# A change to a kernel

A Trainium2 kernel in raw Bass. Each change is traced through the code before it is run; then its result is given, and at the end why.

## The inputs

From the reference program:

~~~python
D_MODEL = 1024
BATCH = 1
SEQ = 1024
DEPTH = 1
CHUNK = 64
N_MEM = 256
EPS = 1e-6
GDN_HEADS = 4
GDN_DK = 128
GDN_DV = 128
CONV_K = 4
DSA_HEADS = 8
DSA_HD = 64
IDX_HEADS = 16
IDX_HD = 64
TOPK_MAX = 256
XA_HEADS = 4
XA_HD = 128
D_FF = ((8 * D_MODEL + 3 * 256 - 1) // (3 * 256)) * 256
GDN_KEY_DIM = GDN_HEADS * GDN_DK
GDN_VAL_DIM = GDN_HEADS * GDN_DV
GDN_CONV_CH = 2 * GDN_KEY_DIM + GDN_VAL_DIM
DSA_DIM = DSA_HEADS * DSA_HD
IDX_Q_DIM = IDX_HEADS * IDX_HD
IN_SPLITS = (GDN_CONV_CH, GDN_VAL_DIM, GDN_HEADS, GDN_HEADS,
             DSA_DIM, DSA_DIM, DSA_DIM, IDX_Q_DIM, IDX_HD, IDX_HEADS)
D_IN = GDN_CONV_CH + GDN_VAL_DIM + 2 * GDN_HEADS + 3 * DSA_DIM + IDX_Q_DIM + IDX_HD + IDX_HEADS
D_MIX = GDN_VAL_DIM + DSA_DIM
XA_DIM = XA_HEADS * XA_HD
kernel_name = "hybrid_gdn_dsa_memxattn_block"
_drawn_inputs = setup_inputs
def setup_inputs(seed: int = 0) -> dict:
    key = jax.random.key(seed)
    ks = jax.random.split(key, 24)
    f32 = jnp.float32
    def dense(k, fan_in, fan_out):
        return jax.random.normal(k, (DEPTH, fan_in, fan_out), f32) * fan_in ** -0.5
    def gain(k, n):
        return 1.0 + 0.02 * jax.random.normal(k, (DEPTH, n), f32)
    x = jax.random.normal(ks[0], (BATCH, SEQ, D_MODEL), f32)
    mem = jax.random.normal(ks[1], (BATCH, N_MEM, D_MODEL), f32)
    dt = jnp.exp(jax.random.uniform(ks[6], (DEPTH, GDN_HEADS), f32, np.log(1e-3), np.log(1e-1)))
    return {
        "x": x,
        "mem": mem,
        "g_mix": gain(ks[2], D_MODEL),
        "w_in": dense(ks[3], D_MODEL, D_IN),
        "conv_w": jax.random.normal(ks[4], (DEPTH, CONV_K, GDN_CONV_CH), f32) * CONV_K ** -0.5,
        "a_log": jnp.log(jax.random.uniform(ks[5], (DEPTH, GDN_HEADS), f32, 1.0, 16.0)),
        "dt_bias": dt + jnp.log(-jnp.expm1(-dt)),
        "g_gdn_out": gain(ks[7], GDN_DV),
        "g_q_dsa": gain(ks[8], DSA_HD),
        "g_k_dsa": gain(ks[9], DSA_HD),
        "w_out": dense(ks[10], D_MIX, D_MODEL),
        "g_xattn": gain(ks[11], D_MODEL),
        "g_mem": gain(ks[12], D_MODEL),
        "w_xq": dense(ks[13], D_MODEL, XA_DIM),
        "w_xkv": dense(ks[14], D_MODEL, 2 * XA_DIM),
        "g_xq": gain(ks[15], XA_HD),
        "g_xk": gain(ks[16], XA_HD),
        "w_xo": dense(ks[17], XA_DIM, D_MODEL),
        "g_ffn": gain(ks[18], D_MODEL),
        "w_gu": dense(ks[19], D_MODEL, 2 * D_FF),
        "w_down": dense(ks[20], D_FF, D_MODEL),
    }
def setup_inputs(seed=0):
    import zlib
    import numpy as np
    out = dict(_drawn_inputs(seed))
    spreads = {}
    factors = {'g_gdn_out': 6.555,
     'g_q_dsa': 8.0,
     'g_k_dsa': 8.0,
     'g_xattn': 8.0,
     'g_mem': 8.0,
     'g_xq': 8.0,
     'g_xk': 8.0,
     'g_ffn': 4.264}
    for name, (base, spread) in spreads.items():
        noise = np.random.default_rng([zlib.crc32(name.encode()), seed]).standard_normal(out[name].shape)
        drawn = base * np.exp(spread * noise) if base else spread * noise
        out[name] = __import__('jax').numpy.asarray(drawn.astype(out[name].dtype))
    for name, factor in factors.items():
        out[name] = (out[name] * factor).astype(out[name].dtype)
    return out
~~~

## The kernel

This version passes the check below. Parts that the changes do not touch are left out, as marked.

~~~python
from contextlib import ExitStack
import concourse.bass as bass
from concourse import mybir
F32 = mybir.dt.float32
F32R = mybir.dt.float32r
ALU = mybir.AluOpType
ACT = mybir.ActivationFunctionType
AX = mybir.AxisListType.X
P = 128
SEQ, D, N_MEM = 1024, 1024, 256
CHUNK = 64
KT = D // P
TT = SEQ // P
BANK = 512
HALVES = SEQ // BANK
EPS = 1e-6
GH, GD = 4, 128
SH, SD = 8, 64
# ... lines 19 to 34 left out
        self.sem, self.names, self.n = sem, list(names), 0
        self.at = {x: i + 1 for i, x in enumerate(self.names)}
    def value(self, name, rnd=0):
        return rnd * len(self.names) + self.at[name]
    def mark(self, ins, name, rnd=0):
        self.n += 1
        assert self.n == self.value(name, rnd), (name, rnd, self.n)
        ins.then_inc(self.sem, 1)
        return ins
    def wait(self, eng, name, rnd=0):
        eng.wait_ge(self.sem, self.value(name, rnd))
def chunks(n):
    return [(c, min(BANK, n - c)) for c in range(0, n, BANK)]
def build_layer(nc, x, mem, g_mix, w_in, conv_w, a_log, dt_bias, g_gdn_out, g_q_dsa, g_k_dsa, w_out,
                g_xattn, g_mem, w_xq, w_xkv, g_xq, g_xk, w_xo, g_ffn, w_gu, w_down, out):
    ctx = ExitStack()
    with ctx:
        base = (nc.sbuf_base + 63) // 64 * 64
        def at(name, shape, kb, dt=F32):
            return nc.alloc_sbuf_tensor_at(name, shape, dt, offset=base + int(kb * KB))
        def sem(name):
            return ctx.enter_context(nc.semaphore(name))
        def steps(name, names):
            return Steps(sem(name), names)
        ps = ctx.enter_context(nc.psum_tensor("ps", [P, 8, BANK], F32))
        z_dram = nc.dram_tensor("z_spill", (GH, P, SEQ), F32, kind="Internal").ap()
        kv_dram = nc.dram_tensor("kv_spill", (P, 2 * 4 * N_MEM), F32, kind="Internal").ap()
# ... lines 62 to 67 left out
        ident = small("ident", P)
# ... lines 69 to 84 left out
        sd = small("sd", 128)
        rs = small("rs", 128)
# ... lines 87 to 94 left out
        sm8 = small("sm8", 64)
        stage = small("stage", P)
        cols_t = small("cols_t", 56)
# ... lines 98 to 100 left out
        HS = at("HS", [P, 2, KT, SEQ], 56, F32R)
        X = at("X", [P, TT, D], 120)
# ... lines 103 to 126 left out
        S = at("S", [P, 2, BANK], 116)
# ... lines 128 to 136 left out
        yB = at("yB", [P, 4, SEQ], 152)
        vtok = at("vtok", [P, TT, BANK], 56)
        L = at("L", [P, 3, SEQ], 72)
        PT = at("PT", [P, 2, SEQ], 84)
        dtok = at("dtok", [P, BANK], 92)
        KW = at("KW", [P, 2, 1024], 168)
        M0 = at("M0", [P, 2, D], 176)
        MT = at("MT", [P, KT, N_MEM], 184)
        kr = at("kr", [P, 4, N_MEM], 194)
        vr = at("vr", [P, 4, N_MEM], 198)
        gM = at("gM", [P, D], 202)
        sqk = at("sqk", [P, 4, N_MEM], 176)
        kv0 = at("kv0", [P, 2, 4 * N_MEM], 140)
        kvX = at("kvX", [P, 2, 4 * N_MEM], 192)
        qX = at("qX", [P, 4, SEQ], 168)
        sqx = at("sqx", [P, 4, SEQ], 56)
        Pb = at("Pb", [P, 2, 4 * N_MEM], 72)
        PTx = at("PTx", [P, 4, 2, BANK], 104)
        AS = at("AS", [P, 2, 2, SEQ], 168, F32R)
        sil = at("sil", [P, SEQ], 184)
        prod = at("prod", [P, SEQ], 188)
        psf = ps[:, :, :].rearrange("p b c -> p (b c)")
        w_in0, w_out0, w_xq0, w_xkv0, w_xo0, w_gu0, w_dn0 = (
            a[0] for a in (w_in, w_out, w_xq, w_xkv, w_xo, w_gu, w_down))
        def cols_of(w, c, n=P):
            return w[:, bass.ds(c, n)].rearrange("(k p) c -> p k c", p=P)
        units = ["small"]
        units += [cols_of(w_in0, C_IQ + a * P) for a in range(8)]
        N_QKV = len(units)
        units += [cols_of(w_in0, C_QKV + a * P) for a in range(12)]
        N_Z = len(units)
# ... lines 168 to 171 left out
        N_KV = len(units)
        units += [cols_of(w_xq0, a * P) for a in range(4)]
        N_XO = len(units)
# ... lines 175 to 178 left out
        ups, pairs, freed = {}, {}, []
        for n in range(N_FF):
            if N_OUT <= n < N_KV or n >= N_XO:
                pairs.setdefault(n - (n - N_OUT) % 2 if n < N_KV else n - (n - N_XO) % 2, len(pairs))
                freed.append(("pair", len(pairs)))
            else:
                ups[n] = len(ups)
                freed.append(("up", len(ups)))
        UPS_FF, PAIRS_FF = len(ups), len(pairs)
# ... lines 188 to 197 left out
        up_freed = sem("up_freed")
# ... lines 199 to 214 left out
        class Norm:
            def __init__(self, tag, X, n, dst, ready, nb=4):
                self.X, self.n, self.dst, self.ready, self.nb = X, n, dst, ready, nb
                self.ss, self.sd, self.rs, self.xn, self.tr, self.hi, self.lo = (
                    sem(f"{tag}_{x}") for x in ("ss", "sd", "rs", "xn", "tr", "hi", "lo"))
# ... lines 220 to 225 left out
        def norm_act(act, m, after=None):
# ... lines 227 to 230 left out
            for t in range(m.n):
# ... lines 232 to 237 left out
                act.activation(sd[:, t:t + 1], ss[:, t:t + 1], ACT.Sqrt, bias=eps_t[:, 0:1],
                               scale=1.0 / D).then_inc(m.sd, 1)
# ... lines 240 to 249 left out
        def norm_dve_tile(dve, m, t, g_count):
            if t == 0:
                dve.wait_ge(gB_in, 16 * g_count)
            dve.wait_ge(m.sd, t + 1)
            dve.reciprocal(rs[:, t:t + 1], sd[:, t:t + 1]).then_inc(m.rs, 1)
            dve.wait_ge(m.rs, t + 1)
            if t >= 2:
                dve.wait_ge(m.tr, 2 * (t - 1))
            dve.scalar_tensor_tensor(xn[:, t % 2, :], m.X[:, t, :], rs[:, t:t + 1], gB[:, :],
                                     ALU.mult, ALU.mult).then_inc(m.xn, 1)
# ... lines 260 to 265 left out
        def norm_pe_tile(pe, m, t):
# ... lines 267 to 269 left out
            for j in range(2):
                for k in range(4):
                    mm = pe.transpose(ps[:, m.bank(t, j), k * P:(k + 1) * P],
                                      xn[:, t % 2, (4 * j + k) * P:(4 * j + k + 1) * P], ident[:, :])
# ... lines 274 to 277 left out
        def up_pe(pe, n, src, width, ncol=P, between=None):
            m = ups[n]
            pe.wait_ge(w_split, n + 1)
            if m >= 2:
                pe.wait_ge(up_freed, m - 1)
            for half, (c, w) in enumerate(chunks(width)):
                acc = ps[0:ncol, 2 * (m % 2) + half, 0:w]
                for k in range(KT):
                    hi, lo = (WS[:, n % RING, s, k * ncol:(k + 1) * ncol] for s in (0, 1))
                    pe.matmul(acc, lo, src[:, 0, k, c:c + w], start=(k == 0), stop=False)
                    pe.matmul(acc, hi, src[:, 1, k, c:c + w], start=False, stop=False)
                    mm = pe.matmul(acc, hi, src[:, 0, k, c:c + w], start=False, stop=(k == KT - 1))
                    if between and half * KT + k + 1 < HALVES * KT:
                        between(half * KT + k)
            mm.then_inc(unit_done, 1)
        def up_bank(n, half):
            return ps[:, 2 * (ups[n] % 2) + half, :]
        def down_pe(pe, slots, split, blk, lhs, ready, after=None):
# ... lines 296 to 340 left out
        norm1 = Norm("n1", X, TT, HS, lambda e, t: e.wait_ge(x_in[t // 2], 16), 2)
        nm_ss, nm_sd, nm_rs, nm_xn, nm_tr, nm_ev = (sem("nm_" + x) for x in ("ss", "sd", "rs", "xn", "tr", "ev"))
# ... lines 343 to 346 left out
        norm2 = Norm("n2", X, TT, HS, lambda e, t: e.wait_ge(down_add, 16 * 3 + 2 * t + 2), 2)
        norm3 = Norm("n3", X, TT, HS, lambda e, t: e.wait_ge(down_add, 16 * 5 + 2 * t + 2), 2)
        LV = range(1, 6)
        g0p = steps("g0_pe", ["stat", "sums"] + [f"bc{e}" for e in range(16)])
        g0a = steps("g0_act", ["beta", "abs", "exp", "ln", "ea"] + [f"sq{u}" for u in range(8)]
                    + ["sd", "ed", "erem", "last"])
        g0d = steps("g0_dve", ["z", "max", "sp", "g", "rs", "rq", "nbed"] + [f"n{e}" for e in range(16)])
        gp = steps("gdn_pe", ["k0", "k1", "v0", "v1", "GQ", "diff", "db0", "db1", "x0"]
                   + [f"{x}{s}" for s in LV for x in (("y", "zt", "z") if s < 5 else ("y", "zt"))] + ["w0", "w1"])
        gd = steps("gdn_dve", ["nk0", "kd0", "nk1", "kd1", "vb0", "vb1", "A1", "Q1", "qd0", "qd1", "TT0"]
                   + [f"{x}{s}" for s in LV for x in (("TT", "T") if s < 5 else ("TT",))])
        ga = steps("gdn_act", ["gA", "gQ", "e0", "e1"] + [f"y{s}" for s in LV] + ["w0", "w1"])
        gl = steps("gdn_pool", ["gM", "gU", "bM", "A", "Q", "X0", "T0"] + [f"X{s}" for s in LV])
        sp_, sd_ = steps("scan_pe", ["v", "s", "o"]), steps("scan_dve", ["S"])
        sa_, sl_ = steps("scan_act", ["vn", "ot"]), steps("scan_pool", ["Sl"])
        tp = steps("gpost_pe", [f"tr{i}" for i in range(TT)])
        T_ON = 6
        td = steps("gpost_dve", ["r0"] + [f"on0{h}" for h in range(4)] + ["r1"] + [f"on1{h}" for h in range(4)]
                   + [f"y{i}" for i in range(TT)])
        ta = steps("gpost_act", [f"q{t}" for t in range(T_ON)] + ["sd0"] + [f"q{t}" for t in range(T_ON, TT)] + ["sd1"])
        z_in = sem("z_in")
        qk_in = [sem(f"qk_in{i}") for i in range(3)]
        d0p = steps("d0_pe", [f"st{e}" for e in range(16)] + [f"bc{e}" for e in range(16)])
        d0a = steps("d0_act", [f"sq{e}" for e in range(16)] + ["sd"])
        d0d = steps("d0_dve", ["rs"] + [f"n{e}" for e in range(16)])
        q_odd, q_pad = sem("q_odd"), sem("q_pad")
        v_tr, v_ev = sem("v_tr"), sem("v_ev")
        lg, Lw, mx, ex, ptr, pte, pvs = (sem("dsa_" + x) for x in ("lg", "L", "max", "exp", "ptr", "pt", "pv"))
        heads = [(t, h) for t in range(TT) for h in range(SH)]
        ptc = [0]
        for t, h in heads:
            ptc.append(ptc[-1] + len(chunks((t + 1) * P)))
        drp, dnd, dtr, dyb = sem("dsa_r"), sem("dsa_norm"), sem("dsa_tr"), sem("dsa_y")
        hs_hi, hs_lo = sem("hs_hi"), sem("hs_lo")
        xr_in = sem("x_again")
# ... lines 382 to 390 stand in the diff
        out_sem = sem("out_stored")
        def bc(ap, shape):
            return ap.to_broadcast(shape)
        def unit_b(t, c0, n):
            return t[:, c0:c0 + n].unsqueeze(2)
        PREP = ["in", "gq", "mask", "decay", "x0"] + [f"{x}{s}" for s in LV for x in "yz"] + ["w"]
        def half_unit(e):
            u, half = e // 2, e % 2
            return u, (kD if u < 4 else qD)[:, u % 4, half * BANK:(half + 1) * BANK], half
        DSA_PARTS = {0: ("top", 0, 0), 1: ("top", 0, 0), 2: ("on", 0, 0), 3: ("sq", 0, 8), 4: ("sq", 8, 16),
                     5: ("sd", 0, 0), 6: ("bc", 0, 8), 7: ("bc", 8, 16)}
        def gdn_order(prep, scan_v, scan_s, dsa):
# ... lines 403 to 419 left out
        def _(sp):
            def load(n, view=None, split_at=None):
# ... lines 422 to 428 left out
                elif N_OUT <= n < N_KV or n >= N_XO:
# ... lines 430 to 479 left out
            for n in range(N_OUT + 2 * RING, N_KV + 2 * RING):
# ... lines 481 to 483 left out
            for n in range(N_KV + 2 * RING, N_FF):
# ... lines 485 to 500 left out
        def _(pool):
# ... lines 502 to 507 left out
            step(pool.memset(ident[:, :], 0.0))
            select(ident[:, :], [[-1, P]], 0, 1, ALU.not_equal, 1.0)
# ... lines 510 to 517 left out
            def split(n_split, slot, land, free, cols):
# ... lines 519 to 522 left out
                pool.tensor_tensor(hi, w, bc(zero1[:, 0:1], [P, cols]), ALU.add).then_inc(w_hi, 1)
# ... lines 524 to 541 left out
            for r in (0, CHUNK):
                rows = slice(r, r + CHUNK)
                for dst, src in ((Us, Ublk), (Ms, Mblk), (I64, ident)):
# ... lines 545 to 559 left out
            def mask_of(m):
                return bc(m.unsqueeze(1), [P, 8, CHUNK])
            def prep(b, part):
                B = b % 2
                if part == "in":
# ... lines 565 to 569 left out
                    for dst, by, m, name in ((gMU[:, 0, :], gdec, Ms, "gM"), (gMU[:, 1, :], gdec, Us, "gU"),
# ... lines 571 to 573 left out
                        gl.mark(pool.tensor_tensor(v8(dst), bc(by[:, 8 * b:8 * b + 8].unsqueeze(2), [P, 8, CHUNK]),
                                                   mask_of(m[:, :]), ALU.mult), name, b)
                elif part == "mask":
                    gd.wait(pool, "A1", b)
                    gl.wait(pool, "bM", b)
                    gl.mark(pool.tensor_tensor(Am[:, :], Am[:, :], Xm[:, :], ALU.mult), "A", b)
                    gd.wait(pool, "Q1", b)
                    gl.mark(pool.tensor_tensor(v8(QKm[:, B, :]), v8(QKm[:, B, :]), mask_of(Us[:, :]), ALU.mult), "Q", b)
                    gl.wait(pool, "A", b)
                    gl.mark(pool.tensor_tensor(v8(Xm[:, :]), v8(Am[:, :]), mask_of(Lev[:, 0:CHUNK]), ALU.mult), "X0", b)
                    gl.wait(pool, "X0", b)
                    gl.mark(pool.tensor_tensor(v8(Tm[:, :]), mask_of(I64[:, :]), v8(Xm[:, :]), ALU.subtract), "T0", b)
                elif part[0] == "z" or part == "decay":
# ... lines 587 to 593 left out
                    gl.mark(pool.tensor_tensor(v8(gam[:, s % 2, :]), v8(Am[:, :]),
                                               mask_of(Lev[:, s * CHUNK:(s + 1) * CHUNK]), ALU.mult), f"X{s}", b)
            def scan_s(c):
# ... lines 597 to 600 left out
                sl_.mark(pool.tensor_tensor(Sl[:, :].rearrange("p (h c) -> p h c", c=P),
                                            S[:, (c + 1) % 2, :].rearrange("p (h c) -> p h c", c=P),
                                            bc(lastb[:, l0:l0 + 4].unsqueeze(2), [P, 4, P]), ALU.mult), "Sl", c)
# ... lines 604 to 609 left out
                split_of(n)
            land0 = [have[i] for i in range(RING)]
            with pool.Fori(0, FFG) as g:
                for j in range(PER):
                    slot = (N_FF + j) % RING
                    if j == 0:
                        pool.wait_ge(down_out, g * 16 + 16 * (PAIRS_FF - 1))
                        free = (unit_done, g * 4 + UPS_FF)
                    elif j < RING:
                        free = (down_out, g * 16 + 16 * PAIRS_FF)
                    else:
                        free = (unit_done, g * 4 + (UPS_FF + j - RING + 1))
# ... lines 622 to 628 stand in the diff
            return t[:, c0:c0 + 32].rearrange("p (t h) -> p t h", h=4)
        def rows_of(c):
            r0 = CHUNK * (c % 2)
            return c // 4, slice(r0, r0 + CHUNK), r0, 4 * ((c % 4) // 2)
        @block.tensor
        def _(pe):
            pe.wait_ge(consts, 1)
            for t in range(2):
                pe.wait_ge(nm_xn, t + 1)
                for j in range(2):
                    for k in range(4):
                        mm = pe.transpose(ps[:, 4 + 2 * t + j, k * P:(k + 1) * P],
                                          xn[:, t, (4 * j + k) * P:(4 * j + k + 1) * P], ident[:, :])
                    mm.then_inc(nm_tr, 1)
            for a in range(8):
# ... lines 644 to 648 left out
                for k in range(KT):
                    mm = pe.matmul(ps[:, 4 + a % 4, 0:N_MEM], KW[:, a % 2, k * P:(k + 1) * P], MT[:, k, :],
# ... lines 651 to 653 left out
            up_pe(pe, 0, HS, SEQ, N_SMALL)
# ... lines 655 to 660 left out
            xkp.mark(mm, "stat")
            for mt in range(2):
                for a in range(4):
                    mm = pe.transpose(ps[:, 4 + mt, a * P:(a + 1) * P], vr[:, a, mt * P:(mt + 1) * P], ident[:, :])
                xkp.mark(mm, f"v{mt}")
            up_pe(pe, 1, HS, SEQ)
            xkd.wait(pe, "rs")
            for j in range(2):
                for q in range(4):
                    col = 4 * j + q
                    mm = pe.matmul(ps[:, 6 + j, q * P:(q + 1) * P], bc(rs[:, 64 + col:65 + col], [P, P]), ident[:, :],
                                   start=True, stop=True)
                xkp.mark(mm, f"bc{j}")
            xka.wait(pe, "v1")
            pe.wait_ge(small_ev, 2)
            for t in range(TT):
                mm = pe.transpose(ps[:, 4, t * 24:(t + 1) * 24], wT[0:24, t * P:(t + 1) * P], ident[0:24, 0:24])
            mm.then_inc(wba_tr, 1)
            pe.wait_ge(row_in, 16 * 10)
            pe.transpose(ps[:, 5, 0:53], stage[0:53, :], ident[0:53, 0:53]).then_inc(cols_ev, 1)
            up_pe(pe, 2, HS, SEQ)
# ... lines 682 to 684 left out
            for a in range(8):
# ... lines 686 to 699 left out
                up_pe(pe, a + 3, HS, SEQ, between=between)
            for n in range(11, N_OUT):
                up_pe(pe, n, HS, SEQ)
# ... lines 703 to 708 left out
            g0p.mark(mm, "stat")
# ... lines 710 to 715 left out
            for e in range(16):
# ... lines 717 to 719 left out
                for q in range(4):
                    col = u * TT + half * 4 + q
                    mm = pe.matmul(ps[:, e % 4, q * P:(q + 1) * P], bc(rs[:, col:col + 1], [P, P]), ident[:, :],
                                   start=True, stop=True)
                g0p.mark(mm, f"bc{e}")
            meet(0, pe)
            def per_unit(b, fn):
                for ul in range(8):
                    for par in range(2):
                        r = slice(CHUNK * par, CHUNK * par + CHUNK)
                        mm = fn(ul, par, r)
                return mm
            def prep(b, part):
                B = b % 2
                if part == "in":
# ... lines 735 to 737 left out
                    for src, b0 in ((4, 0), (8, 2)):
                        for tl in range(2):
                            tok = slice((2 * b + tl) * P, (2 * b + tl + 1) * P)
                            for h in range(4):
                                mm = pe.transpose(ps[:, b0 + tl, h * P:(h + 1) * P], QKV[:, src + h, tok], ident[:, :])
                            gp.mark(mm, ("k" if src == 4 else "v") + str(tl), b)
                elif part == "gq":
                    gd.wait(pe, "kd1", b)
                    def gq(bank, src):
                        def fn(ul, par, r):
                            c0 = (2 * b + ul // 4) * P + par * CHUNK
                            c = slice(c0, c0 + CHUNK)
# ... lines 750 to 758 left out
                elif part == "decay":
                    ga.wait(pe, "gQ", b)
                    for j in range(2):
                        for q in range(4):
                            col = 8 * b + 4 * j + q
                            mm = pe.matmul(ps[:, 2 + j, q * P:(q + 1) * P], bc(gdec[:, col:col + 1], [P, P]),
# ... lines 765 to 788 left out
                elif part == "w":
                    gd.wait(pe, "TT5", b)
                    for ul in range(8):
                        for par in range(2):
                            r = slice(CHUNK * par, CHUNK * par + CHUNK)
                            c = slice(ul * CHUNK, (ul + 1) * CHUNK)
# ... lines 795 to 837 left out
            def dsa(part, e0, e1):
                for e in range(e0, e1):
                    u, src, half = half_unit(e)
                    if part == "sq":
# ... lines 842 to 846 left out
                        d0p.mark(mm, f"st{e}")
                    elif part == "bc":
                        d0d.wait(pe, "rs")
                        if e >= 4:
                            d0d.wait(pe, f"n{e - 4}")
                        for q in range(4):
                            c = 2 * (u * TT + half * 4 + q)
                            for j in range(2):
                                mm = pe.matmul(ps[SD * j:SD * (j + 1), e % 4, q * P:(q + 1) * P],
                                               bc(rs[:, c + j:c + j + 1], [P, SD]), ident[:, :], start=True, stop=True)
                        d0p.mark(mm, f"bc{e}")
            gdn_order(prep, scan_v, scan_s, dsa)
            meet(0, pe)
            for t in range(TT):
                if t >= 2:
                    pe.wait_ge(v_ev, t - 1)
                for a in range(4):
                    mm = pe.transpose(ps[:, 6 + t % 2, a * P:(a + 1) * P], vraw[:, a, t * P:(t + 1) * P], ident[:, :])
                mm.then_inc(v_tr, 1)
            for t in range(TT):
# ... lines 867 to 869 left out
                for h in range(4):
                    mm = pe.transpose(ps[:, t % 4, h * P:(h + 1) * P], QKV[:, h, t * P:(t + 1) * P], ident[:, :])
# ... lines 872 to 881 left out
            def probs_tr(i):
                t, h = heads[i]
                pe.wait_ge(ex, i + 1)
                for k, (c, w) in enumerate(chunks((t + 1) * P)):
                    if ptc[i] + k >= 2:
                        pe.wait_ge(pte, ptc[i] + k - 1)
                    for q in range(w // P):
                        mm = pe.transpose(ps[:, 4 + (ptc[i] + k) % 2, q * P:(q + 1) * P],
                                          L[:, i % 3, c + q * P:c + (q + 1) * P], ident[:, :])
# ... lines 891 to 900 left out
            def out_tr(t):
                pe.wait_ge(dnd, t + 1)
                for a in range(4):
                    mm = pe.transpose(ps[:, 6 + t % 2, a * P:(a + 1) * P], dtok[:, a * P:(a + 1) * P], ident[:, :])
# ... lines 905 to 921 left out
                def after(r):
                    for t in ((), (0,), (1, 2), (3, 4))[r]:
                        norm_pe_tile(pe, m, t)
                return after
            def norm_after(m):
                for t in range(5, TT):
                    norm_pe_tile(pe, m, t)
                pe.wait_ge(m.lo, 2 * TT)
            for p in range(4):
                n = N_OUT + 2 * p
                down_pe(pe, [n % RING, (n + 1) % RING], n + 2, 16 * p if p else None,
# ... lines 933 to 957 stand in the diff
                    pe.wait_ge(xex, 4 * (t - 1))
                for h in range(4):
                    b0 = 2 * (t % 2) + h // 2
                    mm = pe.matmul(ps[:, b0, (h % 2) * N_MEM:(h % 2 + 1) * N_MEM], qX[:, h, t * P:(t + 1) * P],
# ... lines 962 to 970 stand in the diff
                        pe.wait_ge(xpte, 2 * (t - 1) + j + 1)
                    for q in range(4):
                        mm = pe.transpose(ps[:, 4 + j, q * P:(q + 1) * P],
                                          Pb[:, t % 2, (4 * j + q) * P:(4 * j + q + 1) * P], ident[:, :])
                    mm.then_inc(xptr, 1)
                if t % 4 == 3:
                    g = t // 4
                    pe.wait_ge(xpte, 2 * t + 2)
                    for h in range(4):
                        i = 4 * g + h
                        if i >= 2:
# ... lines 982 to 988 left out
            for p in range(2):
                n = N_XO + 2 * p
                down_pe(pe, [n % RING, (n + 1) % RING], n + 2, 16 * (4 + p),
                        lambda s, t: [HS[:, a, 2 * p + s, t * P:(t + 1) * P] for a in (0, 1)],
                        lambda s: None, norm_beside(norm3) if p else None)
            norm_after(norm3)
            with pe.Fori(0, FFG) as g:
                for j in range(4):
# ... lines 997 to 1002 left out
                    for half in range(HALVES):
                        c = slice(half * BANK, (half + 1) * BANK)
                        for k in range(KT):
                            hi, lo = (WS[:, slot, s, k * P:(k + 1) * P] for s in (0, 1))
                            pe.matmul(ps[:, b0 + half, :], lo, HS[:, 0, k, c], start=(k == 0), stop=False)
                            pe.matmul(ps[:, b0 + half, :], hi, HS[:, 1, k, c], start=False, stop=False)
                            mm = pe.matmul(ps[:, b0 + half, :], hi, HS[:, 0, k, c], start=False, stop=(k == KT - 1))
# ... lines 1010 to 1014 left out
        def _(act):
            def clink(ins):
                link("a", act, a_chain, ins)
            act.wait_ge(consts, 1)
            act.wait_ge(m_in, 16)
            for t in range(2):
                act.activation(junk[:, t, :], M0[:, t, :], ACT.Square, accum_out=ss[:, 64 + t:65 + t]).then_inc(nm_ss, 1)
                act.wait_ge(nm_ss, t + 1)
                act.activation(sd[:, 64 + t:65 + t], ss[:, 64 + t:65 + t], ACT.Sqrt, bias=eps_t[:, 0:1],
                               scale=1.0 / D).then_inc(nm_sd, 1)
# ... lines 1025 to 1032 left out
            def kv_act(a):
                act.wait_ge(kv_done, a + 1)
                act.activation((kr if a < 4 else vr)[:, a % 4, :], ps[:, 4 + a % 4, 0:N_MEM], ACT.Copy).then_inc(kv_ev, 1)
# ... lines 1036 to 1042 left out
            for half in range(HALVES):
                c = slice(half * BANK, (half + 1) * BANK)
# ... lines 1045 to 1048 left out
            xkp.wait(act, "stat")
            xka.mark(act.activation(sd[:, 64:72], ps[:, 6, 0:8], ACT.Sqrt, bias=eps_t[:, 0:1], scale=1.0 / GD), "sd")
# ... lines 1051 to 1053 left out
            def queries(a):
# ... lines 1055 to 1057 left out
                for half in range(HALVES):
                    for j in range(2):
                        r = slice(SD * j, SD * j + SD)
# ... lines 1061 to 1066 left out
            act.activation(wcol(0, IH), w4[:, :, 0:IH], ACT.Copy, scale=IH ** -0.5 * SD ** -0.5).then_inc(wba_ev, 1)
            act.activation(wcol(IH, 8), w4[:, :, IH:24], ACT.Copy).then_inc(wba_ev, 1)
            act.wait_ge(cols_ev, 1)
            act.activation(cols_t[:, 0:53], ps[:, 5, 0:53], ACT.Copy)
            act.activation(cols_t[:, 53:54], ps[:, 5, 49:50], ACT.Copy, scale=SD ** -0.5)
            act.activation(cols_t[:, 54:55], ps[:, 5, 51:52], ACT.Copy, scale=GD ** -0.5).then_inc(cols_sb, 1)
# ... lines 1073 to 1086 left out
            for u in range(12):
                n = N_QKV + u
                act.wait_ge(unit_done, ups[n] + 1)
# ... lines 1090 to 1092 left out
                act.activation(raw[:, u % 2, 3 + BANK:3 + SEQ], up_bank(n, 1), ACT.Copy).then_inc(up_freed, 1)
# ... lines 1094 to 1097 left out
            for v in range(16):
                n = N_Z + v
                act.wait_ge(unit_done, ups[n] + 1)
# ... lines 1101 to 1105 left out
                ins.then_inc(up_freed, 1)
                act.wait_ge(up_freed, ups[n] + 1)
# ... lines 1108 to 1115 left out
            g0a.mark(act.activation(gtmp[:, 32:64], gtmp[:, 32:64], ACT.Exp, scale=-1.0), "exp")
# ... lines 1117 to 1121 left out
            g0p.wait(act, "stat")
            g0a.mark(act.activation(sd[:, 0:64], ps[:, 4, 0:64], ACT.Sqrt, bias=eps_t[:, 0:1]), "sd")
# ... lines 1124 to 1128 left out
            def prep(b, part):
                B = b % 2
                if part == "gq":
# ... lines 1132 to 1135 left out
                    ga.mark(act.activation(gam[:, 1, :], ps[:, 3, :], ACT.Exp), "gQ", b)
# ... lines 1137 to 1159 left out
            def o_rms(i, t0, t1):
                ta.wait(act, f"q{t1 - 1}")
                ta.mark(act.activation(gtmp[:, 4 * t0:4 * t1], ss[:, 4 * t0:4 * t1], ACT.Sqrt, bias=eps_t[:, 0:1],
                                       scale=1.0 / GD), f"sd{i}")
            def dsa(part, e0, e1):
                if part == "on":
                    o_rms(0, 0, T_ON)
                elif part == "sq":
                    for e in range(e0, e1):
# ... lines 1169 to 1171 left out
                        if e >= 2:
                            d0p.wait(act, f"st{e - 2}")
                        d0a.mark(act.activation(sqh[:, e % 2, :], src, ACT.Square), f"sq{e}")
                elif part == "sd":
                    d0p.wait(act, "st15")
                    d0a.mark(act.activation(sd[:, 0:128], ps[:, 7, 0:128], ACT.Sqrt, bias=eps_t[:, 0:1],
                                            scale=1.0 / SD), "sd")
# ... lines 1179 to 1201 left out
            def exp_of(i):
# ... lines 1203 to 1207 left out
                act.activation(L[:, i % 3, 0:n], L[:, i % 3, 0:n], ACT.Exp, bias=sm8[:, i % 4:i % 4 + 1],
                               accum_out=sm8[:, 8 + 8 * (t % 2) + h:9 + 8 * (t % 2) + h]).then_inc(ex, 1)
# ... lines 1210 to 1224 left out
                pt_of(i)
                if heads[i][1] == 5 and heads[i][0]:
                    y_tile(heads[i][0] - 1)
            y_tile(TT - 1)
            meet(1, act)
            for k in range(KT):
                src = yA[:, k, :] if k < 4 else yB[:, k - 4, :]
                act.activation(HS[:, 0, k, :], src, ACT.Copy).then_inc(hs_hi, 1)
            norm_act(act, norm2)
            for u in range(4):
                n = N_KV + u
# ... lines 1236 to 1245 stand in the diff
                if t >= 2:
                    act.wait_ge(xptr, 2 * (t - 1))
# ... lines 1248 to 1253 stand in the diff
            for t in range(TT):
                if t + 1 < TT:
                    xprobs(t + 1)
                if t == 4:
                    act.wait_ge(xo_, 4)
                for j in range(2):
                    act.wait_ge(xptr, 2 * t + j + 1)
                    act.activation(PTx[:, 2 * j:2 * j + 2, :, (t % 4) * P:(t % 4 + 1) * P],
                                   ps[:, 4 + j, :].rearrange("p (h m c) -> p h m c", h=2, c=P), ACT.Copy).then_inc(xpte, 1)
                if t % 4 == 3:
                    for h in range(4):
                        i = t - 3 + h
                        act.wait_ge(xo_, i + 1)
                        act.activation(HS[:, 0, h, (t // 4) * BANK:(t // 4 + 1) * BANK], ps[:, 6 + i % 2, :],
# ... lines 1268 to 1271 left out
            with act.Fori(0, FFG) as g:
                for f in range(2):
                    act.wait_ge(unit_done, g * 4 + (UPS_FF + 2 * f + 1))
                    act.wait_ge(f_prod, g * 4 + (2 * f + 1))
                    for half in range(HALVES):
                        c = slice(half * BANK, (half + 1) * BANK)
                        act.activation(sil[:, c], ps[:, half, :], ACT.Silu).then_inc(f_sil, 1)
                    act.wait_ge(down_out, g * 16 + 16 * PAIRS_FF)
                    for half in range(HALVES):
                        c = slice(half * BANK, (half + 1) * BANK)
# ... lines 1282 to 1284 left out
        def _(dve):
            def clink(ins):
                link("d", dve, d_chain, ins)
            dve.wait_ge(gM_in, 16)
            for t in range(2):
                dve.wait_ge(nm_sd, t + 1)
                dve.reciprocal(rs[:, 64 + t:65 + t], sd[:, 64 + t:65 + t]).then_inc(nm_rs, 1)
                dve.wait_ge(nm_rs, t + 1)
                dve.scalar_tensor_tensor(xn[:, t, :], M0[:, t, :], rs[:, 64 + t:65 + t], gM[:, :],
                                         ALU.mult, ALU.mult).then_inc(nm_xn, 1)
            dve.wait_ge(nm_tr, 4)
            norm_dve(dve, norm1, 1)
            for half in range(HALVES):
                dve.wait_ge(small_ev, half + 1)
                c = slice(half * BANK, (half + 1) * BANK)
                for r in (0, SD):
                    ins = dve.tensor_tensor(kI[r:r + SD, 1, c], ps[0:SD, half, :], kI[0:SD, 0, c].bitcast(F32),
                                            ALU.subtract)
            ins.then_inc(up_freed, 1)
            def queries_lo(a):
                for half in range(HALVES):
                    c = slice(half * BANK, (half + 1) * BANK)
                    dve.wait_ge(qi_hi, 2 * a + half + 1)
                    for j in range(2):
                        r, o = slice(SD * j, SD * j + SD), slice(SD * (1 - j), SD * (2 - j))
                        ins = dve.tensor_tensor(qI[o, a % 2, j, c], up_bank(a + 1, half)[r, :],
                                                qI[r, a % 2, j, c].bitcast(F32), ALU.subtract)
                ins.then_inc(qi_lo, 1)
                dve.wait_ge(qi_lo, a + 1)
                dve.sem_inc(up_freed, 1)
            xka.wait(dve, "sd")
            xkd.mark(dve.reciprocal(rs[:, 64:72], sd[:, 64:72]), "rs")
# ... lines 1317 to 1326 stand in the diff
                acc = score[:, EOFF[t] + c:EOFF[t] + c + w]
                weight = wba[:, t * 24 + 2 * a + j:t * 24 + 2 * a + j + 1]
                dve.wait_ge(relu_out, e + 1)
                if e < PER_J:
                    dve.tensor_scalar(acc, relu[:, e % 3, 0:w], weight, None, ALU.mult).then_inc(acc_out, 1)
                else:
                    dve.wait_ge(acc_out, e + 1 - PER_J)
                    dve.scalar_tensor_tensor(acc, relu[:, e % 3, 0:w], weight, acc, ALU.mult,
                                             ALU.add).then_inc(acc_out, 1)
            dve.wait_ge(acc_out, len(entries))
            for t in range(TT):
                clink(dve.memset(score[0:CHUNK, EOFF[t + 1] - CHUNK:EOFF[t + 1]], TAKEN))
            clink(dve.memset(raw[:, 0, 0:3], 0.0))
            clink(dve.memset(raw[:, 1, 0:3], 0.0))
# ... lines 1341 to 1354 left out
            for u in range(12):
                dve.wait_ge(up_freed, ups[N_QKV + u] + 1)
# ... lines 1357 to 1359 left out
                clink(dve.tensor_scalar(y, r[:, 0:SEQ], tap(u, 0), None, ALU.mult))
                for k in range(1, 4):
                    ins = dve.scalar_tensor_tensor(y, r[:, k:k + SEQ], tap(u, k), y, ALU.mult, ALU.add)
                    if k < 3:
                        clink(ins)
# ... lines 1365 to 1369 left out
            g0d.mark(dve.tensor_tensor(th(gtmp), wcol(20, 4), bc(dtB[:, :].unsqueeze(1), [P, TT, 4]), ALU.add), "z")
# ... lines 1371 to 1377 left out
            g0d.mark(dve.scalar_tensor_tensor(th(gdec), th(gtmp, 64), -1.0, bc(alB[:, :].unsqueeze(1), [P, TT, 4]),
                                              ALU.mult, ALU.mult), "g")
            g0a.wait(dve, "sd")
            g0d.mark(dve.reciprocal(rs[:, 0:64], sd[:, 0:64]), "rs")
            g0d.wait(dve, "rs")
            g0d.mark(dve.tensor_scalar(rs[:, 0:32], rs[:, 0:32], GD ** -0.5, None, ALU.mult), "rq")
            g0a.wait(dve, "ed")
            g0d.mark(dve.scalar_tensor_tensor(nbed[:, :], gtmp[:, 96:128], -1.0, beta[:, :], ALU.mult, ALU.mult), "nbed")
            for e in range(16):
                u, c = e // 2, slice((e % 2) * BANK, (e % 2 + 1) * BANK)
                g0p.wait(dve, f"bc{e}")
                g0d.mark(dve.tensor_tensor(QKV[:, u, c], QKV[:, u, c], ps[:, e % 4, :], ALU.mult), f"n{e}")
            dve.wait_ge(consts, 2)
            clink(dve.scalar_tensor_tensor(negdist[:, :], negdist[:, :], -1.0, negdist[:, :], ALU.mult, ALU.min))
            clink(dve.memset(negdist[0:CHUNK, SEQ - CHUNK:SEQ], -BIG))
# ... lines 1393 to 1397 left out
            def prep(b, part):
                B = b % 2
                if part == "in":
# ... lines 1401 to 1404 left out
                    for tl in range(2):
                        sc = slice(8 * b + 4 * tl, 8 * b + 4 * tl + 4)
                        gp.wait(dve, f"k{tl}", b)
                        for dst, by, name in ((nkbd[:, tl * BANK:(tl + 1) * BANK], nbed, "nk"),
                                              (kdec[:, B, tl * BANK:(tl + 1) * BANK], erem, "kd")):
                            gd.mark(dve.tensor_tensor(v4(dst), v4(ps[:, tl, :]), bc(by[:, sc].unsqueeze(2), [P, 4, P]),
                                                      ALU.mult), f"{name}{tl}", b)
                    for tl in range(2):
                        sc = slice(8 * b + 4 * tl, 8 * b + 4 * tl + 4)
                        gp.wait(dve, f"v{tl}", b)
                        gd.mark(dve.tensor_tensor(v4(vb[:, B, tl * BANK:(tl + 1) * BANK]), v4(ps[:, 2 + tl, :]),
                                                  bc(beta[:, sc].unsqueeze(2), [P, 4, P]), ALU.mult), f"vb{tl}", b)
                elif part == "mask":
# ... lines 1418 to 1420 left out
                    gd.mark(dve.tensor_tensor(Am[:, :], ps[:, 0, :], gam[:, 0, :], ALU.mult), "A1", b)
                    ga.wait(dve, "gQ", b)
                    gd.mark(dve.tensor_tensor(QKm[:, B, :], ps[:, 1, :], gam[:, 1, :], ALU.mult), "Q1", b)
                elif part == "decay":
                    for j in range(2):
                        ga.wait(dve, f"e{j}", b)
                        tok = slice((2 * b + j) * P, (2 * b + j + 1) * P)
                        gd.mark(dve.tensor_tensor(v4(qdec[:, B, j * BANK:(j + 1) * BANK]), QKV[:, 0:4, tok],
                                                  v4(gam[:, j, :]), ALU.mult), f"qd{j}", b)
                elif part == "x0":
                    gp.wait(dve, "x0", b)
                    gd.mark(dve.tensor_tensor(v8(TTm[:, B, :]), bc(I64[:, :].unsqueeze(1), [P, 8, CHUNK]),
# ... lines 1433 to 1452 left out
                    sd_.mark(dve.tensor_tensor(new, Sl[:, :], ps[:, 6, :], ALU.add), "S", c)
                else:
                    sd_.mark(dve.tensor_copy(new, ps[:, 6, :]), "S", c)
            def scale_o(i, t0, t1):
                ta.wait(dve, f"sd{i}")
# ... lines 1458 to 1460 left out
                for h in range(4):
                    o = QKV[:, h, t0 * P:t1 * P].rearrange("p (t c) -> p t c", c=P)
                    td.mark(dve.tensor_tensor(o, o, bc(ro[:, :, h:h + 1], [P, t1 - t0, P]), ALU.mult), f"on{i}{h}")
            def logit_bias(t):
                s = score[:, EOFF[t]:EOFF[t + 1]]
                nd = negdist[:, (TT - 1 - t) * P:SEQ]
                if (t + 1) * P <= TOPK:
                    clink(dve.tensor_copy(s, nd))
                else:
                    clink(dve.tensor_scalar(s, s, TAKEN, -BIG, ALU.is_gt, ALU.mult))
                    clink(dve.tensor_tensor(s, s, nd, ALU.add))
            def dsa(part, e0, e1):
# ... lines 1473 to 1480 left out
                elif part == "sd":
                    d0a.wait(dve, "sd")
                    d0d.mark(dve.reciprocal(rs[:, :], sd[:, :]), "rs")
                elif part == "bc":
                    for e in range(e0, e1):
                        u, src, half = half_unit(e)
                        d0p.wait(dve, f"bc{e}")
                        d0d.mark(dve.scalar_tensor_tensor(src, src, gK if u < 4 else gQ, ps[:, e % 4, :],
                                                          ALU.mult, ALU.mult), f"n{e}")
# ... lines 1490 to 1494 left out
            for t in range(TT):
                tp.wait(dve, f"tr{t}")
                td.mark(dve.scalar_tensor_tensor(yA[:, :, t * P:(t + 1) * P], blocks(t % 4), gO,
                                                 zS[:, :, t * P:(t + 1) * P], ALU.mult, ALU.mult), f"y{t}")
            meet(2, dve)
            def out_tile(t):
                dve.wait_ge(pvs, SH * (t + 1))
                sums = sm8[:, 8 + 8 * (t % 2):16 + 8 * (t % 2)]
                dve.reciprocal(sm8[:, 24:32], sums).then_inc(drp, 1)
# ... lines 1504 to 1506 left out
                dve.tensor_tensor(dtok[:, :].rearrange("p (h c) -> p h c", c=SD),
                                  ps[:, 6 + t % 2, :].rearrange("p (h c) -> p h c", c=SD),
                                  bc(sm8[:, 24:32].unsqueeze(2), [P, SH, SD]), ALU.mult).then_inc(dnd, 1)
            for i, (t, h) in enumerate(heads):
# ... lines 1511 to 1514 left out
                dve.scalar_tensor_tensor(L[:, i % 3, 0:n], score[:, EOFF[t]:EOFF[t + 1]], 2.0 ** -(h + 1),
                                         psf[:, 2 * (i % 2) * BANK:2 * (i % 2) * BANK + n], ALU.mult,
# ... lines 1517 to 1520 left out
                dve.tensor_reduce(sm8[:, i % 4:i % 4 + 1], L[:, i % 3, 0:n], AX, ALU.max, negate=True).then_inc(mx, 1)
# ... lines 1522 to 1529 left out
                return after
            def norm_after(m, g_count):
                for t in (TT - 2, TT - 1):
                    norm_dve_tile(dve, m, t, g_count)
                norm_dve_lo(dve, m, TT - 1)
            for k in range(KT):
                src = yA[:, k, :] if k < 4 else yB[:, k - 4, :]
                dve.wait_ge(hs_hi, k + 1)
                dve.tensor_tensor(HS[:, 1, k, :], src, HS[:, 0, k, :].bitcast(F32), ALU.subtract).then_inc(hs_lo, 1)
            dve.wait_ge(xr_in, 16)
            for p in range(4):
                down_dve(dve, 16 * p, first=(p == 0), after=norm_beside(norm2, 2) if p == 3 else None)
# ... lines 1542 to 1559 stand in the diff
                    xmax(t + 1)
                dve.wait_ge(xex, 4 * (t + 1))
                if t:
                    dve.wait_ge(xpn, t)
                dve.reciprocal(sm8[:, 24:28], sm8[:, 8 + 4 * (t % 2):12 + 4 * (t % 2)]).then_inc(xr, 1)
                dve.wait_ge(xr, t + 1)
                pv = Pb[:, t % 2, :].rearrange("p (h c) -> p h c", c=N_MEM)
                dve.tensor_tensor(pv, pv, bc(sm8[:, 24:28].unsqueeze(2), [P, 4, N_MEM]), ALU.mult).then_inc(xpn, 1)
                if t % 4 == 3:
                    for h in range(4):
                        i = t - 3 + h
                        c = slice((t // 4) * BANK, (t // 4 + 1) * BANK)
                        dve.wait_ge(xohi, i + 1)
                        dve.tensor_tensor(HS[:, 1, h, c], ps[:, 6 + i % 2, :], HS[:, 0, h, c].bitcast(F32),
# ... lines 1574 to 1579 left out
            with dve.Fori(0, FFG) as g:
                for f in range(2):
# ... lines 1582 to 1584 left out
                    for half in range(HALVES):
                        c = slice(half * BANK, (half + 1) * BANK)
                        dve.wait_ge(f_sil, g * 4 + (2 * f + half + 2))
                        dve.tensor_tensor(prod[:, c], sil[:, c], ps[:, 2 + half, :], ALU.mult).then_inc(f_prod, 1)
                    for half in range(HALVES):
                        c = slice(half * BANK, (half + 1) * BANK)
# ... lines 1591 to 1610 left out
~~~

## The check

Each version is built for the chip and then run in the instruction-level simulator with its race detector on. The run must end, and the outputs must be finite and agree with the reference within bounds. A version can fail by a data race, a semaphore race, a deadlock, NaN or inf, wrong values, a read of memory that it has not written, or a refusal by the build. The simulator fills memory that was never written with NaN and refuses most reads of bytes that still belong to an earlier tile.

## Change 1, to the kernel above

~~~diff
--- before.py
+++ after.py
@@ -382,9 +382,10 @@
         xkp = steps("xk_pe", ["stat", "v0", "v1", "bc0", "bc1"])
         xka = steps("xk_act", ["sq", "sd", "v0", "v1"])
         xkd = steps("xk_dve", ["rs", "n0", "n1"])
-        x0p = steps("xq_pe", ["stat"] + [f"bc{e}" for e in range(8)])
+        x0p = steps("xq_pe", [f"st{u}" for u in range(4)])
         x0a = steps("xq_act", [f"sq{u}" for u in range(4)] + ["sd"])
-        x0d = steps("xq_dve", ["rs"] + [f"n{e}" for e in range(8)])
+        x0d = steps("xq_dve", ["rs"])
+        x_max = sem("xa_rawmax")
         xlg, xmx, xex, xr, xpn, xptr, xpte = (sem("xa_" + x) for x in ("lg", "max", "exp", "r", "pn", "ptr", "pt"))
         xo_, xohi, xolo = sem("xa_o"), sem("xa_ohi"), sem("xa_olo")
         f_sil, f_prod, f_hi, f_lo = sem("ff_silu"), sem("ff_prod"), sem("ff_hi"), sem("ff_lo")
@@ -622,7 +623,7 @@
                     split(g * PER + (N_FF + j), slot, g * 32 + (have[slot] + 16 * (1 + j // RING)), free, 1024)
         def tap(u, k):
             return cols_t[:, k * 12 + u:k * 12 + u + 1]
-        gO, gQ, gK, gXQ, gXK = (cols_t[:, c:c + 1] for c in (48, 53, 50, 54, 52))
+        gO, gQ, gK, gXQ, gXK, gXKQ = (cols_t[:, c:c + 1] for c in (48, 53, 50, 54, 52, 55))
         def wcol(c0, n):
             return wba[:, :].rearrange("p (t c) -> p t c", c=24)[:, :, c0:c0 + n]
         def th(t, c0=0):
@@ -933,25 +934,17 @@
                         lambda s, t: [HS[:, a, 2 * p + s, t * P:(t + 1) * P] for a in (0, 1)],
                         lambda s: pe.wait_ge(hs_lo, 2 * p + s + 1), norm_beside(norm2) if p == 3 else None)
             norm_after(norm2)
-            for n in range(N_KV, N_XO):
-                up_pe(pe, n, HS, SEQ)
-            for u in range(4):
+            def xq_sums(u):
                 x0a.wait(pe, f"sq{u}")
                 for t in range(TT):
                     mm = pe.matmul(ps[:, 4, u * TT + t:u * TT + t + 1], sqx[:, u, t * P:(t + 1) * P],
                                    ones1[:, 0:1], start=True, stop=True)
-            x0p.mark(mm, "stat")
-            x0d.wait(pe, "rs")
-            for e in range(8):
-                u, half = e // 2, e % 2
-                if e >= 4:
-                    x0d.wait(pe, f"n{e - 4}")
-                for q in range(4):
-                    col = u * TT + half * 4 + q
-                    mm = pe.matmul(ps[:, e % 4, q * P:(q + 1) * P], bc(rs[:, col:col + 1], [P, P]), ident[:, :],
-                                   start=True, stop=True)
-                x0p.mark(mm, f"bc{e}")
-            x0d.wait(pe, "n7")
+                x0p.mark(mm, f"st{u}")
+            for u in range(4):
+                up_pe(pe, N_KV + u, HS, SEQ)
+                if u:
+                    xq_sums(u - 1)
+            pe.wait_ge(up_freed, ups[N_XO - 1] + 1)
             pe.wait_ge(kv_in, 16)
             def xlogits(t):
                 if t >= 2:
@@ -962,9 +955,12 @@
                                    kvX[:, 0, h * N_MEM:(h + 1) * N_MEM], start=True, stop=True)
                 mm.then_inc(xlg, 1)
             xlogits(0)
+            xq_sums(3)
             for t in range(TT):
                 if t + 1 < TT:
                     xlogits(t + 1)
+                if t == 0:
+                    x0a.wait(pe, "sd")
                 pe.wait_ge(xpn, t + 1)
                 for j in range(2):
                     if t:
@@ -1236,10 +1232,9 @@
                 act.wait_ge(unit_done, ups[n] + 1)
                 act.activation(qX[:, u, 0:BANK], up_bank(n, 0), ACT.Copy)
                 act.activation(qX[:, u, BANK:SEQ], up_bank(n, 1), ACT.Copy).then_inc(up_freed, 1)
-            act.wait_ge(up_freed, ups[N_XO - 1] + 1)
-            for u in range(4):
+                act.wait_ge(up_freed, ups[n] + 1)
                 x0a.mark(act.activation(sqx[:, u, :], qX[:, u, :], ACT.Square), f"sq{u}")
-            x0p.wait(act, "stat")
+            x0p.wait(act, "st3")
             x0a.mark(act.activation(sd[:, 0:32], ps[:, 4, 0:32], ACT.Sqrt, bias=eps_t[:, 0:1], scale=1.0 / GD), "sd")
             def xprobs(t):
                 act.wait_ge(xmx, t + 1)
@@ -1248,6 +1243,7 @@
                 for h in range(4):
                     act.activation(Pb[:, t % 2, h * N_MEM:(h + 1) * N_MEM],
                                    ps[:, 2 * (t % 2) + h // 2, (h % 2) * N_MEM:(h % 2 + 1) * N_MEM], ACT.Exp,
+                                   scale=rs[:, h * TT + t:h * TT + t + 1],
                                    bias=sm8[:, 4 * (t % 2) + h:4 * (t % 2) + h + 1],
                                    accum_out=sm8[:, 8 + 4 * (t % 2) + h:9 + 4 * (t % 2) + h]).then_inc(xex, 1)
             xprobs(0)
@@ -1317,10 +1313,11 @@
             queries_lo(0)
             dve.wait_ge(wba_ev, 2)
             dve.wait_ge(cols_sb, 1)
+            clink(dve.tensor_tensor(gXKQ, gXK, gXQ, ALU.mult))
             for j in range(2):
                 xkp.wait(dve, f"bc{j}")
                 xkd.mark(dve.scalar_tensor_tensor(kv0[:, 0, j * BANK:(j + 1) * BANK], kr[:, 2 * j:2 * j + 2, :].rearrange(
-                    "p a c -> p (a c)"), gXK, ps[:, 6 + j, :], ALU.mult, ALU.mult), f"n{j}")
+                    "p a c -> p (a c)"), gXKQ, ps[:, 6 + j, :], ALU.mult, ALU.mult), f"n{j}")
             for e, (a, j, t, c, w) in enumerate(entries):
                 if e % PER_A == 0 and a + 1 < 8:
                     queries_lo(a + 1)
@@ -1542,18 +1539,17 @@
             norm_after(norm2, 2)
             x0a.wait(dve, "sd")
             x0d.mark(dve.reciprocal(rs[:, 0:32], sd[:, 0:32]), "rs")
-            for e in range(8):
-                u, c = e // 2, slice((e % 2) * BANK, (e % 2 + 1) * BANK)
-                x0p.wait(dve, f"bc{e}")
-                x0d.mark(dve.scalar_tensor_tensor(qX[:, u, c], qX[:, u, c], gXQ, ps[:, e % 4, :],
-                                                  ALU.mult, ALU.mult), f"n{e}")
+            x0d.wait(dve, "rs")
             def xmax(t):
                 dve.wait_ge(xlg, t + 1)
                 if t >= 2:
                     dve.wait_ge(xex, 4 * (t - 1))
-                dve.tensor_reduce(sm8[:, 4 * (t % 2):4 * (t % 2) + 4],
-                                  psf[:, 2 * (t % 2) * BANK:2 * (t % 2 + 1) * BANK].rearrange("p (h c) -> p h c", c=N_MEM),
-                                  AX, ALU.max, negate=True).then_inc(xmx, 1)
+                raw_max = sm8[:, 32 + 4 * (t % 2):36 + 4 * (t % 2)]
+                dve.tensor_reduce(raw_max, psf[:, 2 * (t % 2) * BANK:2 * (t % 2 + 1) * BANK].rearrange(
+                    "p (h c) -> p h c", c=N_MEM), AX, ALU.max, negate=True).then_inc(x_max, 1)
+                dve.wait_ge(x_max, t + 1)
+                dve.tensor_tensor(sm8[:, 4 * (t % 2):4 * (t % 2) + 4], raw_max,
+                                  rs[:, 0:32].rearrange("p (h t) -> p t h", t=TT)[:, t, :], ALU.mult).then_inc(xmx, 1)
             xmax(0)
             for t in range(TT):
                 if t + 1 < TT:
~~~

### Trace

1. The hunks in order.
- Steps: `x0p` becomes `st0..st3`, `x0d` keeps only `rs`, and semaphore `x_max` is new.
- Gains: new name `gXKQ` is column 55 of `cols_t`.
- Tensor engine: `xq_sums(u)` (bank 4, columns 8u..8u+7) is interleaved with `up_pe(N_KV + u)`. The broadcasts are gone, and there are new waits on `up_freed` and on `x0a` "sd".
- Scalar engine: the Square into `sqx[:, u, :]` moves inside the unit loop, and the wait for the last unit becomes a wait for unit u.
- Scalar engine, `xprobs`: Exp gains `scale=rs[:, h*TT+t]`.
- Vector engine: `gXKQ` is written once, and `kv0` is scaled by it.
- Vector engine: the multiply of `qX` is removed. `xmax` writes `sm8[:, 32:40]`, then multiplies by `rs`.

2. Is the algebra kept? The logits have token p of tile t on partition p, since the stationary operand is `qX[:, h, t*P:(t+1)*P]`. The sums put `sqx[:, u, t*P:(t+1)*P]` against ones into `ps[:, 4, u*TT+t]`, so token p is again on partition p. `rs[:, h*TT+t]` is therefore a per-token [P, 1] scale. Head gains lie along the contraction dim, so gXK times gXQ on the key side gives the same product. Column 54 already carries GD ** -0.5. The row maximum scales with `rs`, which is positive, so `-max(raw) * rs` is the right bias for `exp(scale*raw + bias)`. The algebra closes.

3. Column 55: `cols_t = small("cols_t", 56)` has columns 0..55, and the scalar engine writes 0:53, 53 and 54. The vector engine waits for `cols_sb` before it reads 52 and 54. The write goes through `clink`, which calls `link`, whose body is left out. In the conv lines, `clink(dve.tensor_scalar(y, ...))` is followed by a read of `y`, so it is used there to order a same-engine read-after-write. Legal operands: three [P, 1] SBUF views from one partition start. No fault shows.

4. `sm8[:, 32:40]`: the tile is 64 wide and the printed uses end at 31. At t=0 the reduce writes 32:36, `x_max` reaches 1, the wait is for 1, and the multiply then reads it. At t=1 it is 36:40 with count 2; at t=7, 36:40 with count 8. The second operand, a rearranged `rs[:, 0:32]` at `[:, t, :]`, is [P, 4] with step 8, matching h*TT+t. `x0d.wait(dve, "rs")` comes before. Ordered.

5. Step counts: `x0p` is marked st0, st1, st2 in the loop at u=1, 2, 3, then st3 after `xlogits(0)`. That is four marks for four names, in order. `x0d` has one mark and `x0a` five: sq0..sq3, then sd. The scalar engine waits on st3 before "sd". The tensor engine reaches `xq_sums(3)` after `xlogits(0)`, which needs only `up_freed` and `kv_in`. The "sd" wait at t=0 comes after st3 has been issued. No cycle.

6. Bank 4: `up_pe` uses `2 * (m % 2) + half`, banks 0..3, so the sums do not meet it. Each sums column is one matmul with start and stop. A start clears bits and not data, as the Trainium skill's PSUM page says, so earlier columns keep their values. The transposes to `ps[:, 4 + j]` at t=0 come after "sd", whose Sqrt is the reader of bank 4. Bank 4 closes.

7. Logit banks: `xlogits(0)` writes 0 and 1, `xlogits(1)` writes 2 and 3. `pe.wait_ge(up_freed, ups[N_XO - 1] + 1)` holds them until the last unit's copies are out, and that also covers `qX`. Closed.

8. Now the moved Square. `sqx = at("sqx", [P, 4, SEQ], 56)` takes 4 * 1024 * 4 = 16384 bytes, so 56 KiB to 72 KiB, with `sqx[:, u, :]` at 56 + 4u. What else lives there? `HS = at("HS", [P, 2, KT, SEQ], 56, F32R)` is 2 * 8 * 4 KiB = 64 KiB, from 56 to 120. Row `HS[:, 0, k, :]` starts at 56 + 4k. So `sqx[:, u, :]` is exactly the bytes of `HS[:, 0, u, :]`.

9. Is HS still needed at that time? `up_pe(pe, N_KV + u, HS, SEQ)` reads `src[:, 0, k, c:c + w]` for k = 0..7 in both halves, as the moving operand, for all of u = 0, 1, 2, 3. In the old order the scalar engine waited on `up_freed >= ups[N_XO - 1] + 1` before the first Square. That follows `unit_done` of the last unit, so every read of HS was over.

10. Run the new order by hand.
- u=0: the tensor engine finishes unit 0 and `mm.then_inc(unit_done, 1)` fires. The scalar engine copies the two banks, waits for `up_freed >= ups[N_KV] + 1`, and writes `sqx[:, 0, :]`, which is `HS[:, 0, 0, :]`.
- Meanwhile the tensor engine goes straight to `up_pe(N_KV + 1)`. Its waits are `w_split` and `up_freed >= m - 1`. The latter is met by the unit before unit 0, so nothing waits for the Square. It reads `HS[:, 0, 0, 0:512]` at k=0 of half 0, and `HS[:, 0, 0, 512:1024]` at k=0 of half 1.
- `xq_sums(0)` with its wait on sq0 comes only after unit 1 has been issued.

So the write of sq0 and the reads of unit 1 are ordered by nothing, in either direction.

11. Middle and last trips: `up_pe(N_KV + 2)` reads k=0 after `xq_sums(0)` waited on sq0, so it certainly takes squares of q in place of normalized activations. It also overlaps sq1 on `HS[:, 0, 1, :]`. Unit 3 reads rows 0 and 1 already overwritten and races with sq2. Only sq3 is safe, since it needs the `unit_done` of unit 3. Even if the race were settled kindly, units 2 and 3 would give wrong queries.

12. Could another buffer be meant? The diff moves no address, and no printed line gives `sqx` another place after `at("sqx", ..., 56)`. The old full wait was the only ordering, and the diff removes it.

13. Rest, briefly: `rs` as the Exp scale is written before `xmx` can rise, and the scalar engine waits on `xmx`. A [P, 1] pointer scale is legal there. `Pb` at 72 KiB also lies in HS, but `xprobs` comes after "sd", behind st3, which follows all units. That is ordered.

14. Weighing: the unordered pair in step 10 exists on every schedule, because no semaphore joins sq0 to unit 1's reads. The race detector should meet it first, at sq0 against `up_pe(N_KV + 1)`. Wrong values from steps 10 and 11 would come later. The forecast is a data race on SBUF 56 to 60 KiB.

Verdict before the run: it fails with a data race (chance of passing: 3 in 100).

### Result

The version failed with a data race.

~~~text
RaceCondition: Single-core race (core 0)
WRITE(sqx_132) without proper synchronization with prior op READ(HS_81) which is PE instruction #5496, but this WRITE is only synchronized with PE instructions through #5493.
Prior Instruction I-7429 :  PE Matmult out=[dt.float32@ps_set:[[4096, 128], [1, 512]]] in=[dt.float32r@HS_81_set:[[16384, 128], [1, 512]], dt.float32r@WS_80_set+2048:[[6144, 128], [1, 128]]] start_tensor_calc=False stop_tensor_calc=False tile_size=(128, 128) tile_position=(0, 0) 
Current Instruction I-10147 : ACT Activation wait:S[up_freed]>=38 out=[dt.float32@sqx_132_set:[[4096, 128], [1, 1024]]] in=[dt.float32@qX_131_set:[[4096, 128], [1, 1024]], 0, 1, 0] func=ActivationFunctionType.Square  update:S[xq_act]++1
~~~

## Trying a fix

Step 10 found it: `up_freed` >= 38 is unit `N_KV`'s square, ordered behind PE #5493, that unit's last matmul; #5496 is the next unit's k=0 high-by-high read of `HS_81`. `sqx` needs bytes outside `HS`; 184 to 192 KiB likely stands idle.

~~~diff
--- before.py
+++ after.py
@@ -150,5 +150,5 @@
         kvX = at("kvX", [P, 2, 4 * N_MEM], 192)
         qX = at("qX", [P, 4, SEQ], 168)
-        sqx = at("sqx", [P, 4, SEQ], 56)
+        sqx = at("sqx", [P, 2, SEQ], 184)
         Pb = at("Pb", [P, 2, 4 * N_MEM], 72)
         PTx = at("PTx", [P, 4, 2, BANK], 104)
@@ -938,5 +938,5 @@
                 x0a.wait(pe, f"sq{u}")
                 for t in range(TT):
-                    mm = pe.matmul(ps[:, 4, u * TT + t:u * TT + t + 1], sqx[:, u, t * P:(t + 1) * P],
+                    mm = pe.matmul(ps[:, 4, u * TT + t:u * TT + t + 1], sqx[:, u % 2, t * P:(t + 1) * P],
                                    ones1[:, 0:1], start=True, stop=True)
                 x0p.mark(mm, f"st{u}")
@@ -1234,5 +1234,5 @@
                 act.activation(qX[:, u, BANK:SEQ], up_bank(n, 1), ACT.Copy).then_inc(up_freed, 1)
                 act.wait_ge(up_freed, ups[n] + 1)
-                x0a.mark(act.activation(sqx[:, u, :], qX[:, u, :], ACT.Square), f"sq{u}")
+                x0a.mark(act.activation(sqx[:, u % 2, :], qX[:, u, :], ACT.Square), f"sq{u}")
             x0p.wait(act, "st3")
             x0a.mark(act.activation(sd[:, 0:32], ps[:, 4, 0:32], ACT.Sqrt, bias=eps_t[:, 0:1], scale=1.0 / GD), "sd")
~~~

Two 4 KiB slots fill 184 to 192 KiB, between `qX` and `kvX`; `MT` is dead and `sil` and `prod` come later. Square u=2 follows unit 2's `unit_done`, hence `xq_sums(0)`; square u=3 likewise follows `xq_sums(1)`. No count changes. The remaining risk is a left-out tile or load at that address, or a fault hidden in the later attention steps. Early `MT` there speaks against a permanent tile, so passing is likely. Chance of passing: 86 in 100.

The patched version passed the check.

The run confirms the new address and the two slots together; neither was run alone, and the patched version was not run on a chip. The patch cures the fault: it adds no wait and keeps the Squares between the units. It gives up four separate slots, which costs no order that the printed code needs. That 184 to 192 KiB stood idle was a guess at left-out lines.

## Why change 1 failed

A buffer placed by fixed offset may be written only after the reads that still need what its bytes hold, under whatever name they read it. Between two engines that order has to come from a wait, directly or through a chain. The rule applies here because `sqx` and `HS` share the offset 56. Before the change, every Square stood after the unit loop, so the loop's `act.wait_ge(unit_done, ups[n] + 1)` for the last unit already put it behind that unit's reads. The wait `act.wait_ge(up_freed, ups[N_XO - 1] + 1)` came after that and implied the same order.

A chip would be harmed: engines run independently, and the third unit's matmuls follow the wait for sq0, so they read squares where activations belong.

The trace in hindsight. The forecast was right, and steps 8 to 10 decided it. Step 12 is wrong to call the old full wait the only ordering: the scalar engine had already waited on `unit_done` of the last unit, and what lost the order was the move of the Square into the loop, ahead of that wait. Step 3 rested on the left-out body of `link`, which `clink` calls; the patched version leaves that line unchanged and passes, which settles the doubt for this check. The pass likewise bears out the orders closed in steps 4, 5, 7 and 13 and the use of bank 4 in step 6. The wrong values forecast in step 11 were not reached by the failing run; they come from the same overlap, so the patched version lacks them.

To carry over. When a write is moved earlier past a wait for a whole group of units, compare its fixed address range with every buffer that the remaining units still use, because the order that the move gives up may have been the only thing protecting an alias.
